# A change to a kernel

A Trainium2 kernel in Tile. Each change is traced through the code before it is run; then its result is given, and at the end why.

## The inputs

From the reference program:

~~~python
D_MODEL = 2048
BATCH = 1
SEQ = 256
DEPTH = 1
GRID_W = 64
CTX_LEN = 256
EPS = 1e-6
ATT_HEADS = 16
ATT_KV_HEADS = 4
ATT_GROUP = ATT_HEADS // ATT_KV_HEADS
ATT_HEAD_DIM = 128
ATT_WIDTH = ATT_HEADS * ATT_HEAD_DIM
ATT_KV_WIDTH = ATT_KV_HEADS * ATT_HEAD_DIM
WINDOW = 128
Q_BLOCK = 128
ROPE_BASE = 10000.0
HG_HEADS = 16
HG_EXPAND = 128
HG_HEAD_V = 128
HG_FDIM = HG_HEADS * HG_EXPAND
HG_VDIM = HG_HEADS * HG_HEAD_V
CHUNK = 64
LB_REST_INIT = 1.5
N_BRANCH = 2
OFF_ATT_Q = 0
OFF_ATT_K = OFF_ATT_Q + ATT_WIDTH
OFF_ATT_V = OFF_ATT_K + ATT_KV_WIDTH
OFF_ATT_G = OFF_ATT_V + ATT_KV_WIDTH
OFF_HG_Q = OFF_ATT_G + ATT_WIDTH
OFF_HG_FF = OFF_HG_Q + HG_FDIM
OFF_HG_FB = OFF_HG_FF + HG_FDIM
OFF_HG_I = OFF_HG_FB + HG_FDIM
OFF_HG_G = OFF_HG_I + HG_VDIM
OFF_MERGE = OFF_HG_G + HG_VDIM
IN_COLS = OFF_MERGE + N_BRANCH * D_MODEL
kernel_name = 'hybrid_hgrn2_swa_sink_block'
_drawn_inputs = setup_inputs
def setup_inputs(seed: int = 0) -> dict:
    key = jax.random.key(seed)
    ks = jax.random.split(key, 17)
    f32 = jnp.float32
    nrm = lambda k, shape: jax.random.normal(k, shape, dtype=f32)
    return {
        'x': nrm(ks[0], (BATCH, SEQ, D_MODEL)),
        'c': nrm(ks[1], (BATCH, D_MODEL)),
        'ctx': nrm(ks[2], (BATCH, CTX_LEN, D_MODEL)),
        'c_ctx': nrm(ks[3], (D_MODEL,)),
        'w_ada': nrm(ks[4], (DEPTH, D_MODEL, 3 * D_MODEL)) * (0.5 * D_MODEL ** -0.5),
        'b_ada': nrm(ks[5], (DEPTH, 3 * D_MODEL)) * 0.02,
        'norm_gain': 1.0 + 0.02 * nrm(ks[6], (DEPTH, D_MODEL)),
        'w_in': nrm(ks[7], (DEPTH, D_MODEL, IN_COLS)) * D_MODEL ** -0.5,
        'b_merge': nrm(ks[8], (DEPTH, N_BRANCH, D_MODEL)) * 0.02,
        'lb_logits_fwd': (0.1 * nrm(ks[9], (DEPTH + 1, HG_FDIM))).at[-1].add(LB_REST_INIT),
        'lb_logits_bwd': (0.1 * nrm(ks[10], (DEPTH + 1, HG_FDIM))).at[-1].add(LB_REST_INIT),
        'hgrn_norm_gain': 1.0 + 0.02 * nrm(ks[11], (DEPTH, HG_VDIM)),
        'w_o_hgrn': nrm(ks[12], (DEPTH, HG_VDIM, D_MODEL)) * HG_VDIM ** -0.5,
        'sink_logits': nrm(ks[13], (DEPTH, ATT_HEADS)) * 0.5,
        'w_o_attn': nrm(ks[14], (DEPTH, ATT_WIDTH, D_MODEL)) * ATT_WIDTH ** -0.5,
        'w_out': nrm(ks[15], (DEPTH, D_MODEL, D_MODEL)) * D_MODEL ** -0.5,
        'final_norm_gain': 1.0 + 0.02 * nrm(ks[16], (D_MODEL,)),
    }
def setup_inputs(seed=0):
    import zlib
    import numpy as np
    out = dict(_drawn_inputs(seed))
    spreads = {}
    factors = {'ctx': 6.502,
     'c_ctx': 3.121,
     'b_ada': 5.965,
     'norm_gain': 8.0,
     'b_merge': 21.596,
     'lb_logits_fwd': 2.936,
     'lb_logits_bwd': 2.984,
     'hgrn_norm_gain': 39.943,
     'sink_logits': 8.0,
     'final_norm_gain': 8.418}
    for name, (base, spread) in spreads.items():
        noise = np.random.default_rng([zlib.crc32(name.encode()), seed]).standard_normal(out[name].shape)
        drawn = base * np.exp(spread * noise) if base else spread * noise
        out[name] = jnp.asarray(drawn.astype(out[name].dtype))
    for name, factor in factors.items():
        out[name] = (out[name] * factor).astype(out[name].dtype)
    return out
~~~

## The kernel

This version passes the check below. Parts that the changes do not touch are left out, as marked.

~~~python
from contextlib import ExitStack
import concourse.bass as bass
import concourse.tile as tile
from concourse import mybir
from concourse._compat import with_exitstack
F32 = mybir.dt.float32
F32R = mybir.dt.float32r
U8 = mybir.dt.uint8
AF = mybir.ActivationFunctionType
ALU = mybir.AluOpType
PSUM = bass.MemoryType.PSUM
P = 128
D = 2048
T = 256
KT = D // P
HD = 128
EPS = 1e-6
NEG = -3.0e38
PRIO = 100000
C_Q, C_K, C_V, C_G = 0, 2048, 2560, 3072
C_HQ, C_FF, C_FB, C_HI, C_HG = 5120, 7168, 9216, 11264, 13312
C_MA, C_MB = 15360, 17408
K_ID = 0
K_COS = 128
K_SIN = K_COS + 2 * HD
K_TRI = K_SIN + 2 * HD
K_END = K_TRI + 2 * P
LEVELS = (1, 2, 4, 8, 16, 32, 64)
@with_exitstack
def block_kernel(ctx: ExitStack, tc: tile.TileContext, x, c, cx, c_ctx, w_ada, b_ada, norm_gain, w_in,
                 b_merge, lb_f, lb_b, hg_gain, w_oh, sink, w_oa, w_out, fin_gain, cst, msk, out):
    nc = tc.nc
# ... lines 33 to 38 stand in the diff
    ps = ctx.enter_context(pl("ps", 1, space=PSUM))
    def row_bcast(src, n):
        return bass.AP(src.tensor, src.offset, [[0, P], [1, n]])
    def wload(w, row0, nk, col0, ncol, rp=None):
        raw = (rp or wp).tile([P, 1024], F32, tag="raw", name="raw", bufs=8 if rp else 4)
        rv = raw[:, : len(col0) * nk * ncol].rearrange("p (g k c) -> p g k c", g=len(col0), k=nk)
        for g, co in enumerate(col0):
            nc.sync.dma_start(rv[:, g], w[row0: row0 + nk * P, co: co + ncol].rearrange("(k p) c -> p k c", p=P))
        return raw, rv
    def wchunk(w, row0, nk, col0, ncol):
        cl = col0 if isinstance(col0, tuple) else (col0,)
        raw, rv = wload(w, row0, nk, cl, ncol)
        h = wp.tile([P, 1024], F32R, tag="wh", name="wh", bufs=3)
        lo = wp.tile([P, 1024], F32R, tag="wl", name="wl", bufs=3)
        n = len(cl) * nk * ncol
        with tc.high_priority(PRIO):
            act.activation(h[:, :n], raw[:, :n], AF.Copy)
            dve.tensor_tensor(lo[:, :n], raw[:, :n], h[:, :n].bitcast(F32), op=ALU.subtract)
        parts = [(h[:, g * nk * ncol: (g + 1) * nk * ncol].rearrange("p (k c) -> p k c", k=nk),
                  lo[:, g * nk * ncol: (g + 1) * nk * ncol].rearrange("p (k c) -> p k c", k=nk)) for g in range(len(cl))]
# ... lines 59 to 65 left out
    def proj_tok_g(w, col0, src, toks, also=None):
        banks = [bank() for _ in toks]
        for k0 in range(0, KT, 2):
            h, lo = wchunk(w, k0 * P, 2, col0, 512)
            for i, t in enumerate(toks):
                for j in range(2):
                    mm3(banks[i], src(k0 + j, t), (h[:, j, :], lo[:, j, :]), k0 + j == 0, k0 + j == KT - 1)
            if also:
                also(k0)
            yield
        return banks
    def proj_tok(*a):
        g = proj_tok_g(*a)
        while True:
            try:
                next(g)
            except StopIteration as e:
                return e.value
    def proj_col_chunk(banks, ch, k0, ntok, nk=4, j0=0):
        h, lo = ch
        for i in range(2):
            cs = slice(i * P, (i + 1) * P)
            for j in range(j0, j0 + nk):
                kt = k0 + j
                mm3(banks[i][:, :ntok], (h[:, j, cs], lo[:, j, cs]), (xH[:, kt, :ntok], xL[:, kt, :ntok]),
                    kt == 0, kt == KT - 1)
    def proj_col(w, col0, ntok):
        banks = [bank() for _ in range(2)]
# ... lines 94 to 108 stand in the diff
        return f"al{turn[0] + 1}"
    def rstd_of(ss, n, rs):
        w = ss.shape[1]
        pool.tensor_scalar(rs, ss, 1.0 / n, EPS, op0=ALU.mult, op1=ALU.add)
        pool.tensor_tensor(rs, rs, mhalf[:, :w], op=ALU.pow)
# ... lines 114 to 143 stand in the diff
            cc = cg[:, k0 + j: k0 + j + 1]
            if k0 + j == 0:
                dve.tensor_scalar(acc, wr[:, j, :], cc, None, op0=ALU.mult)
            else:
                dve.scalar_tensor_tensor(acc, wr[:, j, :], cc, acc, op0=ALU.mult, op1=ALU.add)
    def gate_end(acc, g):
# ... lines 150 to 164 stand in the diff
            nc.scalar.dma_start(cs[:, :P], cst[:, :P])
            nc.sync.dma_start(crow[0:16, :], c.rearrange("o (r p) -> (o r) p", p=P))
            nc.sync.dma_start(crow[16:32, :], rv(c_ctx))
            nc.sync.dma_start(crow[32:48, :], rv(b_ada[4096:6144]))
            csig = st.tile([32, P], F32, name="csig")
            act.activation(csig, crow[:32], AF.Sigmoid)
            dve.tensor_tensor(crow[:32], csig, crow[:32], op=ALU.mult)
            tp = ps.tile([P, 512], F32, tag="tp", name="tp")
            pe.transpose(tp[:, :48], crow, ident[:48, :48])
# ... lines 174 to 196 stand in the diff
                else:
                    dve.scalar_tensor_tensor(junk, h, 1.0, h, op0=ALU.mult, op1=ALU.mult,
                                             accum_out=ssy[:, i, n: n + 1])
            dve.tensor_reduce(ssx[:, i: i + 1], ssy[:, i, :], mybir.AxisListType.X, ALU.add)
            rstd_of(ssx[:, i: i + 1], D, rsx[:, i: i + 1])
            for n in range(4):
                blk = X[:, i, n * 512: (n + 1) * 512]
                if n % 2:
                    act.activation(blk, blk, AF.Copy, scale=rsx[:, i: i + 1])
                else:
                    dve.tensor_scalar(blk, blk, rsx[:, i: i + 1], None, op0=ALU.mult)
            for n in range(4):
                blk = X[:, i, n * 512: (n + 1) * 512]
                tk = bank("tk")
                for q in range(4):
                    pe.transpose(tk[:, q * P: (q + 1) * P], blk[:, q * P: (q + 1) * P], ident)
                if n % 2:
# ... lines 214 to 238 stand in the diff
            dve.tensor_tensor(lm, l4[:, :, 0, :], l4[:, :, 1, :], op=ALU.max)
            for r in range(2):
                dve.tensor_tensor(le[:, :, r, :], l4[:, :, r, :], lm, op=ALU.subtract)
            act.activation(le, le, AF.Exp)
            dve.tensor_tensor(lm, le[:, :, 0, :], le[:, :, 1, :], op=ALU.add)
            dve.reciprocal(lm, lm)
            dve.tensor_tensor(lbc[:, 0:2, :], le[:, :, 0, :], lm, op=ALU.mult)
            dve.tensor_scalar(lbc[:, 2:4, :], lbc[:, 0:2, :], -1.0, 1.0, op0=ALU.mult, op1=ALU.add)
        def first_pieces(first, kts):
            for kt in kts:
                if kt % 2 == 0:
                    chs["p"] = wchunk(w_in, kt * P, 2, (C_FF, C_FB), 256)
                if kt % 4 == 0:
                    chs["q"] = wchunk(w_in, kt * P, 4, C_FF + 256, 256)
                proj_col_chunk(first[0], chs["p"][0], kt - kt % 2, 512, 1, kt % 2)
                yield
                proj_col_chunk(first[1], chs["p"][1], kt - kt % 2, 512, 1, kt % 2)
# ... lines 256 to 301 stand in the diff
        h0 = 4 * g + 2 * p
        hs = slice(2 * p * HD, (2 * p + 2) * HD)
        A = hp.tile([P, 4, 512], F32, tag="A", name="A")
        X2 = hp.tile([P, 2048], F32, tag="X2", name="X2")
        E = X2[:, :1024].rearrange("p (d h t) -> p d h t", d=2, h=2)
        qk = hp.tile([P, 2, 512], F32, tag="qk", name="qk")
        qT, ksum = qk[:, 0, :], qk[:, 1, :]
        so = hp.tile([P, 2, 512], F32, tag="so", name="so")
        Kmt = hp.tile([P, 2, 512], F32, tag="Km", name="Kmt")
        def v3(ap):
            return ap.rearrange("p (h t) -> p h t", h=2)
        for d in range(2):
            act.activation(v3(A[:, 3 * d, :]), F[d][:, :, 0:T], AF.Identity, scale=-1.0, bias=1.0)
        for i in range(2):
            pool.memset(E[:, 0, i, T - 1: T], 1.0)
            pool.memset(E[:, 1, i, 0:1], 1.0)
            fa = F[0][:, i, T + 1: 512]
            ea = E[:, 0, i, 0: T - 1]
            rev = lambda a: bass.AP(a.tensor, a.offset + T - 2, [list(a.ap[0]), [-1, T - 1]])
            dve.tensor_tensor_scan(rev(ea), rev(fa), zeros[:, : T - 1], 1.0, ALU.mult, ALU.add)
# ... lines 322 to 326 left out
            tw = ps.tile([P, 512], F32, tag="tp", name="tw")
# ... lines 328 to 340 left out
        for i in range(2):
            sg = base.tile([P, 512], F32, tag="sm", name="sgq", bufs=3)
# ... lines 343 to 349 left out
        for a in range(4):
            for c in range(2):
                sl = slice(a * P + 64 * c, a * P + 64 * c + 64)
                pe.matmul(dg[64 * c: 64 * c + 64, sl], ksum[:, sl], qT[:, sl], start=True, stop=True,
                          tile_position=(0, 64 * c))
# ... lines 355 to 365 left out
        while b <= 128:
            al = ps.tile([P, 512], F32, tag=alt(), name="al")
            if b < 128:
                Km = Kmt[:, LEVELS.index(b) % 2, :]
                act.activation(Km.rearrange("p (n two b) -> p n two b", two=2, b=b), mix(0, 3, 0, 512, b), AF.Copy)
                for a in range(4):
                    for c in range(2):
# ... lines 373 to 375 left out
                        if b < 64:
                            o = o.rearrange("p (n two b) -> p n two b", two=2, b=b)
                            mv = mix(1, 1, t0, 64, b)
                        else:
                            mv = A[:, 2 - c, t0: t0 + 64]
# ... lines 381 to 410 left out
            else:
                for a0, par, f in ((0, 0, odd), (2, 1, even)):
                    av = A[:, a0: a0 + 2, :].rearrange("p a (n two b) -> p a n two b", two=2, b=b)[:, :, :, par, :]
                    if b == 128 and a0 == 0:
                        dve.tensor_tensor(av[:, 1], av[:, 1], f[:, 1].unsqueeze(2).to_broadcast([P, n2, b]),
                                          op=ALU.mult)
                    elif b == 128:
                        dve.tensor_tensor(av[:, 0], av[:, 0], f[:, 0].unsqueeze(2).to_broadcast([P, n2, b]),
                                          op=ALU.mult)
                    else:
                        dve.tensor_tensor(av, av, f.unsqueeze(3).to_broadcast([P, 2, n2, b]), op=ALU.mult)
                if b < 128:
                    dve.tensor_tensor(Tn, even, odd, op=ALU.mult)
            Tcur = Tn
            toff += 2 * n2
            b *= 2
        ob = ps.tile([P, 2, 2, HD], F32, tag="o", name="ob")
        for t in range(2):
            tq = slice(t * P, (t + 1) * P)
            for i in range(2):
                o = ob[:, t, i, :]
                hv = slice((2 * p + i) * HD, (2 * p + i + 1) * HD)
                ht = slice(i * T + t * P, i * T + (t + 1) * P)
                pe.matmul(o, AT[:, 2 * i + t, :], v[:, t, hv], start=True, stop=False)
# ... lines 435 to 441 stand in the diff
            for i in range(2):
                act.activation(ot[:, t, i, :], ob[:, t, i, :], AF.Square, accum_out=ss[:, 2 * t + i: 2 * t + i + 1])
        rstd_of(ss, HD, rs)
        for t in range(2):
            for i in range(2):
                dve.scalar_tensor_tensor(ot[:, t, i, :], ob[:, t, i, :], rs[:, 2 * t + i: 2 * t + i + 1],
                                         gate[:, t, (2 * p + i) * HD: (2 * p + i + 1) * HD],
                                         op0=ALU.mult, op1=ALU.mult)
        to = ps.tile([P, 2, 2, HD], F32, tag="tp", name="to")
        for i in range(2):
            for t in range(2):
                pe.transpose(to[:, i, t, :], ot[:, t, i, :], ident)
        for i in range(2):
            h = h0 + i
            gc = cols[:, 112 + h: 113 + h]
            tv = to[:, i].rearrange("p t v -> p (t v)")
            act.activation(bH[:, h, :], tv, AF.Copy, scale=gc)
            dve.scalar_tensor_tensor(bL[:, h, :], tv, gc, bH[:, h, :].bitcast(F32), op0=ALU.mult, op1=ALU.subtract)
# ... lines 460 to 487 stand in the diff
                    act.activation(sg, bg[t], AF.Sigmoid)
                    dve.tensor_tensor(gate[:, t, :], bg[t], sg, op=ALU.mult)
# ... lines 490 to 496 stand in the diff
        return bH[:, kt, sl], bL[:, kt, sl]
    y = [None] * 4
    def merge_gate(bm, n, row, dst):
        bb = biases.pop((row, n), None)
        if bb is None:
            bb = bias_row(row, n)
        for t in range(2):
            dve.tensor_tensor(dst[:, t, :], bm[t], bb, op=ALU.add)
            act.activation(dst[:, t, :], dst[:, t, :], AF.Sigmoid)
    def part_a(n):
        by = proj_tok(w_oh, n * 512, b_st, range(2))
        for t in range(2):
# ... lines 509 to 516 stand in the diff
    for n in range(1, 4):
        part_a(n)
    XH, XL = xH[:, :, T:], xL[:, :, T:]
    def k_mov(j):
        return XH[:, 2 * j: 2 * j + 2, :], XL[:, 2 * j: 2 * j + 2, :]
    def v_st(kt, j):
        r, co = 8 + 2 * kt + j // 2, (j % 2) * HD
        return XH[:, r, co: co + HD], XL[:, r, co: co + HD]
    def split(dh, dl, src, **kw):
        act.activation(dh, src, AF.Copy, **kw)
# ... lines 527 to 536 stand in the diff
            dve.tensor_tensor(dst, src.rearrange("p (h d) -> p h d", h=4), cos, op=ALU.mult)
            tmp = base.tile([P, 4, 2, 2, 32], F32, tag="bb", name="rt", bufs=2)
            sv = src.rearrange("p (h a s d) -> p h a s d", h=4, a=2, s=2)
            sn = cs[:, K_SIN + t * HD: K_SIN + (t + 1) * HD].rearrange("p (a s d) -> p a s d", a=2, s=2)
            for s in range(2):
                dve.tensor_tensor(tmp[:, :, :, s, :], sv[:, :, :, 1 - s, :],
                                  sn[:, :, s, :].unsqueeze(1).to_broadcast([P, 4, 2, 32]), op=ALU.mult)
            tf = tmp.rearrange("p h a s d -> p h (a s d)")
            dve.tensor_tensor(dst, dst, tf, op=ALU.add)
        bk = proj_tok(w_in, C_K, x_st, range(4))
        kr = at.tile([P, 4, 4, HD], F32, tag="A", name="kr")
        for t in range(4):
            if t < 2:
                rope(kr[:, t], bk[t], t)
            else:
                act.activation(kr[:, t], bk[t].rearrange("p (h d) -> p h d", h=4), AF.Copy)
        bv = proj_tok(w_in, C_V, x_st, range(4))
        for t in range(4):
            rows = slice(8 + 2 * t, 10 + 2 * t)
            split(XH[:, rows, :], XL[:, rows, :], bv[t].rearrange("p (r c) -> p r c", r=2))
        def keys():
            for t in range(4):
                tk = ps.tile([P, 512], F32, tag="tp", name="tkk")
                for j in range(4):
                    pe.transpose(tk[:, j * P: (j + 1) * P], kr[:, t, j, :], ident)
                dst = [X[:, t // 2: 8: 2, (t % 2) * P: (t % 2 + 1) * P] for X in (XH, XL)]
                split(dst[0], dst[1], tk.rearrange("p (j t) -> p j t", j=4))
                yield
        def group_in(j, st):
            bq = yield from proj_tok_g(w_in, C_Q + 512 * j, x_st, range(2))
            def turn_q(t):
                qr = base.tile([P, 4, HD], F32, tag="bb", name="qr", bufs=2)
                rope(qr, bq[t], t)
                yield
                tk = ps.tile([P, 512], F32, tag="tp", name="tkq")
                for i in range(4):
                    pe.transpose(tk[:, i * P: (i + 1) * P], qr[:, i, :], ident)
                qh, ql = [X[:, t].rearrange("p h t -> p (h t)") for X in st["q"]]
                act.activation(qh, tk, AF.Copy, scale=HD ** -0.5)
                dve.scalar_tensor_tensor(ql, tk, HD ** -0.5, qh.bitcast(F32), op0=ALU.mult, op1=ALU.subtract)
# ... lines 577 to 583 stand in the diff
                    proj_col_chunk(bg, wchunk(w_in, k0 * P, 4, C_G + 512 * j + 256 * hf, 256), k0, T)
                    yield
                    if (hf, k0) == (0, 4):
                        next(turning[0], None)
                    if (hf, k0) == (0, 0):
                        next(turning[1])
                    if (hf, k0) == (0, 12):
                        next(turning[1], None)
                for i in range(2):
                    sg = base.tile([P, 512], F32, tag="bb", name="sga", bufs=2)
                    act.activation(sg[:, :T], bg[i][:, :T], AF.Sigmoid)
                    dve.tensor_tensor(st["g"][:, 2 * hf + i, :], bg[i][:, :T], sg[:, :T], op=ALU.mult)
        def attend(sts):
            prs, pTs = {}, {}
            def scores(n):
                j, t, i = n // 8, n // 4 % 2, n % 4
                h = 4 * j + i
                sc = ps.tile([P, 512], F32, tag=alt(), name="sc")
# ... lines 602 to 608 stand in the diff
                pr = base.tile([P, 512], F32, tag="sm", name="pr", bufs=3)
                act.activation(pr, sc, AF.Exp, bias=mx[:, 1:2], accum_out=mx[:, 2:3])
                act.activation(mx[:, 3:4], sk[:, h: h + 1], AF.Exp, bias=mx[:, 1:2])
                dve.tensor_tensor(mx[:, 2:3], mx[:, 2:3], mx[:, 3:4], op=ALU.add)
                dve.reciprocal(mx[:, 2:3], mx[:, 2:3])
                act.activation(pr, pr, AF.Copy, scale=mx[:, 2:3])
                prs[n] = pr
            def turned(n):
                i = n % 4
                if i == 0:
                    pTs[n // 4] = [at.tile([P, 4, 4, P], F32R, tag=tg, name="pT") for tg in ("A", "X2")]
                pT = pTs[n // 4]
                tk = ps.tile([P, 4, P], F32, tag="tp", name="tkp")
                for q in range(4):
                    pe.transpose(tk[:, q, :], prs[n][:, q * P: (q + 1) * P], ident)
# ... lines 624 to 630 left out
                br = base.tile([P, 4, P], F32, tag="bb", name="br", bufs=2)
# ... lines 632 to 635 left out
            for n in range(35):
# ... lines 637 to 639 left out
                yield
                with tc.high_priority(2 * PRIO):
# ... lines 642 to 645 left out
                yield
        def run(g):
            for _ in g:
                pass
        def weave(g, filler, n):
            for _ in g:
                for _ in range(n):
                    next(filler, None)
            run(filler)
        def gates_b(n):
            sgb[n] = yield from proj_tok_g(w_in, C_MB + n * 512, x_st, range(2))
        def fill(sts):
# ... lines 658 to 664 stand in the diff
        sts = [{} for _ in range(4)]
        weave(keys(), group_in(0, sts[0]), 2)
        weave(attend(sts), fill(sts), 1)
    xv = [at.tile([P, D], F32, tag=tg, name="xv") for tg in ("A", "X2")]
    fg = [at.tile([P, 1024], F32, tag=tg, name="fg") for tg in Q_TAGS[0]]
    gt = [at.tile([P, 1024], F32, tag=tg, name="gt") for tg in Q_TAGS[1]]
    for t in range(2):
        nc.sync.dma_start(xv[t], x[t * P: (t + 1) * P, :])
        nc.sync.dma_start(fg[t], row_bcast(fin_gain[t * 1024: (t + 1) * 1024], 1024))
    def part_b(n):
        by = proj_tok(w_oa, n * 512, b_st, range(2))
        for t in range(2):
            yt = base.tile([P, 512], F32, tag="sm", name="yt", bufs=3)
            dve.tensor_tensor(yt, by[t], sgb[n][:, t, :], op=ALU.mult)
            dve.tensor_tensor(y[n][:, t, :], y[n][:, t, :], yt, op=ALU.add)
            tk = ps.tile([P, 4, P], F32, tag="tp", name="tky")
            for i in range(4):
                pe.transpose(tk[:, i, :], y[n][:, t, i * P: (i + 1) * P], ident)
            ks = slice(4 * n, 4 * n + 4)
            split(XH[:, ks, t * P: (t + 1) * P], XL[:, ks, t * P: (t + 1) * P], tk)
# ... lines 685 to 691 stand in the diff
            sgb[n + 2] = proj_tok(w_in, C_MB + (n + 2) * 512, x_st, range(2))
    def y_st(kt, t):
        sl = slice(t * P, (t + 1) * P)
        return XH[:, kt, sl], XL[:, kt, sl]
    ones = base.tile([P, 512], F32, tag="sm", name="ones", bufs=3)[:, :P]
    pool.memset(ones, 1.0)
    for n in range(4):
        pg = ps.tile([P, 512], F32, tag="o", name="pg")
        dg = base.tile([P, 4, P], F32, tag="bb", name="dgm", bufs=2)
        for q in range(4):
# ... lines 702 to 708 stand in the diff
        cl = slice(c0, c0 + width)
        ch = slice(c0 % 1024, c0 % 1024 + width)
        ht = base.tile([P, 512], F32, tag="bb", name="ht", bufs=2)[:, :width]
        dve.tensor_tensor(ht, bo, gt[c0 // 1024][:, ch], op=ALU.mult)
        dve.tensor_tensor(xv[t][:, cl], xv[t][:, cl], ht, op=ALU.add)
        sq = base.tile([P, 512], F32, tag="sm", name="fsq", bufs=3)[:, :width]
        act.activation(sq, xv[t][:, cl], AF.Square, accum_out=ssf[:, t, slot: slot + 1])
        if gain:
            dve.tensor_tensor(xv[t][:, cl], xv[t][:, cl], fg[c0 // 1024][:, ch], op=ALU.mult)
    for n in range(3):
        bo = proj_tok(w_out, n * 512, y_st, range(2))
        for t in range(2):
            settle(t, bo[t], n * 512, 512, n)
    bo = [bank() for _ in range(2)]
    for k0 in range(0, KT, 4):
        h, lo = wchunk(w_out, k0 * P, 4, D - 512, 256)
        for t in range(2):
            for j in range(4):
                mm3(bo[t][:, :256], y_st(k0 + j, t), (h[:, j, :], lo[:, j, :]), k0 + j == 0, k0 + j == KT - 1)
    for k0 in range(0, KT, 4):
        raw, _ = wload(w_out, k0 * P, 4, (D - 256,), 256)
        rv = raw.rearrange("p (k c) -> p k c", k=4)
# ... lines 731 to 736 left out
        be = bank()
        for kt in range(KT):
# ... lines 739 to 755 left out
def _constants():
    import numpy as np
    cst = np.zeros((P, K_END), np.float32)
    cst[:, K_ID: K_ID + P] = np.eye(P, dtype=np.float32)
    tok = np.arange(T)
    row, col = (tok // 64).astype(np.float32), (tok % 64).astype(np.float32)
# ... lines 762 to 776 left out
def kernel(**inputs):
# ... lines 778 to 781 left out
    cst, msk = _constants()
# ... lines 783 to 801 left out
~~~

## The check

Each version is built for the chip and then run in the instruction-level simulator with its race detector on. The run must end, and the outputs must be finite and agree with the reference within bounds. A version can fail by a data race, a semaphore race, a deadlock, NaN or inf, wrong values, a read of memory that it has not written, or a refusal by the build. The simulator fills memory that was never written with NaN and refuses most reads of bytes that still belong to an earlier tile. Tile gives a tile its slot at its first write; tiles of one tag take their slots in the order in which the code first writes them, while other ready work may be reordered; a deadlock over slots is found when the kernel is built.

## Change 1, to the kernel above

~~~diff
--- before.py
+++ after.py
@@ -33,6 +33,9 @@
     pe, act, dve, pool = nc.tensor, nc.scalar, nc.vector, nc.gpsimd
     def pl(name, bufs=1, **kw):
         return tc.tile_pool(name=name, bufs=bufs, **kw)
+    few = ctx.enter_context(pl("few", side="right"))
+    fp = ctx.enter_context(pl("fp", side="right"))
+    pad = ctx.enter_context(pl("pad"))
     base = ctx.enter_context(pl("base"))
     wp = ctx.enter_context(pl("wp"))
     pj = ctx.enter_context(pl("pj", 4, space=PSUM))
@@ -94,15 +97,15 @@
         for k0 in range(0, KT, 4):
             proj_col_chunk(banks, wchunk(w, k0 * P, 4, col0, 256), k0, ntok)
         return banks
-    cs = base.tile([P, K_END], F32, name="cs")
+    cs = few.tile([P, K_END], F32, name="cs")
     ident = cs[:, K_ID: K_ID + P]
-    mk = base.tile([P, 8, P], U8, name="mk")
-    mhalf = base.tile([P, 8], F32, name="mhalf")
+    mk = pad.tile([P, 8, P], U8, name="mk")
+    mhalf = pad.tile([P, 8], F32, name="mhalf")
     pool.memset(mhalf, -0.5)
     xH = base.tile([P, KT, 512], F32R, tag="xH", name="xH")
     xL = base.tile([P, KT, 512], F32R, tag="xL", name="xL")
-    cols = base.tile([P, P], F32, name="cols")
-    lbc = base.tile([P, 4, 16], F32, name="lbc")
+    cols = pad.tile([P, P], F32, name="cols")
+    lbc = pad.tile([P, 4, 16], F32, name="lbc")
     turn = [0]
     def alt():
         turn[0] ^= 1
@@ -114,30 +117,28 @@
     def x_st(kt, t):
         sl = slice(t * P, (t + 1) * P)
         return xH[:, kt, sl], xL[:, kt, sl]
-    def ada(k, rp, cT):
+    def contract(lhs, load, w, rp):
         pa = ps.tile([P, 512], F32, tag="al1", name="pa")
+        n = w // P
         for k0 in range(0, KT, 4):
-            for kk in range(k0, k0 + 4, 2):
-                raw = rp.tile([P, 2, 2, 256], F32, tag="raw", name="raw", bufs=8)
-                for s in range(2):
-                    co = s * D + k * P
-                    nc.sync.dma_start(raw[:, s], w_ada[kk * P: (kk + 2) * P, co: co + 256].rearrange(
-                        "(k p) c -> p k c", p=P))
-                for j in range(2):
-                    g = kk - k0 + j
-                    pe.matmul(pa[32 * g: 32 * g + 32, :].rearrange("p (s c) -> p s c", s=2), cT[:, kk + j, :],
-                              raw[:, :, j, :], start=k0 == 0, stop=k0 == KT - 4, tile_position=(0, 32 * g))
+            mv = []
+            for g in range(4):
+                if g == len(mv):
+                    mv += load(k0 + g)
+                pe.matmul(pa[32 * g: 32 * g + 32, :w], lhs[:, k0 + g, :], mv[g], start=k0 == 0, stop=k0 == KT - 4,
+                          tile_position=(0, 32 * g))
             yield
-        part = rp.tile([P, 512], F32, tag="part", name="part", bufs=2)
-        act.activation(part, pa, AF.Copy)
+        part = base.tile([P, 512], F32, tag="bb", name="part", bufs=2)
+        act.activation(part[:, :w], pa[:, :w], AF.Copy)
         yield
         tq = ps.tile([P, 512], F32, tag="tp", name="tq")
-        for q in range(4):
+        for q in range(n):
             pe.transpose(tq[:, q * P: (q + 1) * P], part[:, q * P: (q + 1) * P], ident)
         red = rp.tile([P, 4, 2], F32, tag="red", name="red", bufs=2)
-        dve.tensor_reduce(red, tq.rearrange("p (q g r) -> p q r g", q=4, g=4)[:, :, 0:2, :],
-                          mybir.AxisListType.X, ALU.add)
-        return red
+        with tc.high_priority(2 * PRIO):
+            dve.tensor_reduce(red[:, :n], tq[:, :w].rearrange("p (q g r) -> p q r g", q=n, g=4)[:, :, 0:2, :],
+                              mybir.AxisListType.X, ALU.add)
+        return red[:, :n]
     def gate_chunk(acc, g, k0):
         wr = wload(w_ada, k0 * P, 2, (4096 + 512 * g,), 512)[1][:, 0]
         for j in range(2):
@@ -150,15 +151,20 @@
         tq = ps.tile([P, 512], F32, tag="tp", name="tqg")
         for q in range(4):
             pe.transpose(tq[:, q * P: (q + 1) * P], acc[:, q * P: (q + 1) * P], ident)
-        red = base.tile([P, 4], F32, tag="redg", name="redg")
+        red = pad.tile([P, 4], F32, tag="redg", name="redg")
         dve.tensor_reduce(red, tq.rearrange("p (q k) -> p q k", q=4), mybir.AxisListType.X, ALU.add)
         gv = gcol[:, 4 * g: 4 * g + 4]
         dve.tensor_tensor(gv, red, gv, op=ALU.add)
-    cg = base.tile([P, KT], F32, name="cg")
-    gcol = base.tile([P, KT], F32, name="gcol")
+    cg = pad.tile([P, KT], F32, name="cg")
+    gcol = few.tile([P, KT], F32, name="gcol")
+    biasF = few.tile([P, 6, 2], F32, name="biasF")
+    raw_f = [fp.tile([P, 2, 512], F32, tag=tg, name="rawf", bufs=nb) for tg, nb in (("F0", 2), ("F1", 1), ("F0", 2))]
     with pl("st", reuse_waits="tile") as st:
         cT = st.tile([P, KT, 32], F32, name="cT")
-        rows = st.tile([P, P], F32, name="rows")
+        shT = st.tile([P, KT, 32], F32, name="shT")
+        X = st.tile([P, 4, D], F32, name="X")
+        rows = st.tile([48, P], F32, name="rows")
+        rows2 = st.tile([80, P], F32, name="rows2")
         crow = st.tile([48, P], F32, name="crow")
         rv = lambda a: a.rearrange("(r p) -> r p", p=P)
         with tc.high_priority(3 * PRIO):
@@ -174,23 +180,23 @@
             dve.tensor_copy(gcol, tp[:, 32:48])
             dve.tensor_copy(cg, tp[:, 0:16])
             pool.memset(cT, 0.0)
+            pool.memset(shT, 0.0)
             dve.tensor_copy(cT[:, :, 0:2], tp[:, :32].rearrange("p (i k) -> p k i", i=2))
-        X = st.tile([P, 4, D], F32, name="X")
         nc.scalar.dma_start(rows[0:32, :], b_ada[0:4096].rearrange("(r p) -> r p", p=P))
         nc.scalar.dma_start(rows[32:48, :], rv(norm_gain))
-        nc.scalar.dma_start(rows[48:80, :], lb_f.rearrange("d (r p) -> (d r) p", p=P))
-        nc.scalar.dma_start(rows[80:112, :], lb_b.rearrange("d (r p) -> (d r) p", p=P))
-        nc.scalar.dma_start(rows[112:128, :], rv(hg_gain))
+        nc.scalar.dma_start(rows2[0:32, :], lb_f.rearrange("d (r p) -> (d r) p", p=P))
+        nc.scalar.dma_start(rows2[32:64, :], lb_b.rearrange("d (r p) -> (d r) p", p=P))
+        nc.scalar.dma_start(rows2[64:80, :], rv(hg_gain))
         tp = ps.tile([P, 512], F32, tag="tp", name="tp")
-        pe.transpose(tp[:, :P], rows, ident)
-        dve.tensor_copy(cols, tp[:, :P])
+        pe.transpose(tp[:, :48], rows, ident[:48, :48])
+        dve.tensor_copy(cols[:, :48], tp[:, :48])
         dve.tensor_scalar(cols[:, 16:32], cols[:, 16:32], 1.0, None, op0=ALU.add)
         ssx = st.tile([P, 4], F32, name="ssx")
         ssy = st.tile([P, 4, 4], F32, name="ssy")
         rsx = st.tile([P, 4], F32, name="rsx")
         def turn_x(i):
             for n in range(4):
-                junk = st.tile([P, 512], F32, tag="junk", name="junk", bufs=4)
+                junk = base.tile([P, 512], F32, tag="sm", name="junk", bufs=3)
                 h = X[:, i, n * 512: (n + 1) * 512]
                 if n % 2:
                     act.activation(junk, h, AF.Square, accum_out=ssy[:, i, n: n + 1])
@@ -214,25 +220,45 @@
                     act.activation(blk, tk, AF.Copy)
                 else:
                     dve.tensor_copy(blk, tk)
-        mod = st.tile([P, 2, KT, 2], F32, name="mod")
-        def modulation(k):
-            red = yield from ada(k, st, cT)
-            bcol = cols[:, :32].rearrange("p (s k) -> p s k", s=2)[:, :, k: k + 2].unsqueeze(3).to_broadcast([P, 2, 2, 2])
-            ngc = cols[:, 32 + k: 34 + k].unsqueeze(2).to_broadcast([P, 2, 2])
-            mv = mod[:, :, k: k + 2, :]
+        scl = st.tile([P, KT, 2], F32, name="scl")
+        def modulation(s, k, n):
+            w = n * P
+            def load(kt):
+                return [m[0] for m in columns(w_ada, kt, 1024 // w, (s * D + k * P,), w)]
+            red = yield from contract(cT, load, w, st)
+            bcol = cols[:, 16 * s + k: 16 * s + k + n].unsqueeze(2).to_broadcast([P, n, 2])
             with tc.high_priority(2 * PRIO):
-                dve.tensor_tensor(mv, red.rearrange("p (s k) r -> p s k r", s=2), bcol, op=ALU.add)
-                dve.tensor_tensor(mv[:, 1], mv[:, 1], ngc, op=ALU.mult)
-        def modulate(kt):
+                if s == 0:
+                    dve.tensor_tensor(shT[:, k: k + n, 0:2], red, bcol, op=ALU.add)
+                else:
+                    mv = scl[:, k: k + n, :]
+                    dve.tensor_tensor(mv, red, bcol, op=ALU.add)
+                    ngc = cols[:, 32 + k: 32 + k + n].unsqueeze(2).to_broadcast([P, n, 2])
+                    dve.tensor_tensor(mv, mv, ngc, op=ALU.mult)
+        def columns(w, kt, nk, col0, ncol):
+            rv_ = wload(w, kt * P, nk, col0, ncol, st)[1]
+            return [[rv_[:, g, j, :] for g in range(len(col0))] for j in range(nk)]
+        def halves(t):
+            return [t[:, i * T: (i + 1) * T].rearrange("p (a t) -> p a t", a=2) for i in range(2)]
+        def scaled(kt):
+            with tc.high_priority(2 * PRIO):
+                for i, (h, lo) in enumerate(zip(halves(xH[:, kt, :]), halves(xL[:, kt, :]))):
+                    xv_ = X[:, 2 * i: 2 * i + 2, kt * P: (kt + 1) * P]
+                    sc = scl[:, kt, i: i + 1]
+                    act.activation(h, xv_, AF.Copy, scale=sc)
+                    dve.scalar_tensor_tensor(lo, xv_, sc, h.bitcast(F32), op0=ALU.mult, op1=ALU.subtract)
+        def shifted(kt):
             xm = base.tile([P, 512], F32, tag="sm", name="xm", bufs=3)
             with tc.high_priority(2 * PRIO):
-                for i in range(2):
+                for i, m in enumerate(halves(xm)):
                     xv_ = X[:, 2 * i: 2 * i + 2, kt * P: (kt + 1) * P]
-                    dve.tensor_scalar(xm[:, i * T: (i + 1) * T].rearrange("p (a t) -> p a t", a=2), xv_,
-                                      mod[:, 1, kt, i: i + 1], mod[:, 0, kt, i: i + 1], op0=ALU.mult, op1=ALU.add)
+                    dve.tensor_scalar(m, xv_, scl[:, kt, i: i + 1], shT[:, kt, i: i + 1], op0=ALU.mult, op1=ALU.add)
                 act.activation(xH[:, kt, :], xm, AF.Copy)
                 dve.tensor_tensor(xL[:, kt, :], xm, xH[:, kt, :].bitcast(F32), op=ALU.subtract)
         def bounds():
+            tb = ps.tile([P, 512], F32, tag="tp", name="tp")
+            pe.transpose(tb[:, :80], rows2, ident[:80, :80])
+            dve.tensor_copy(cols[:, 48:128], tb[:, :80])
             l4 = cols[:, 48:112].rearrange("p (d r h) -> p d r h", d=2, r=2)
             lm = st.tile([P, 2, 16], F32, name="lm")
             le = st.tile([P, 2, 2, 16], F32, name="le")
@@ -256,46 +282,104 @@
                 yield
                 proj_col_chunk(first[2], chs["q"], kt - kt % 4, 512, 1, kt % 4)
                 yield
+        def shift_bias(cols0, w, q0):
+            nk = 1024 // (w * len(cols0))
+            def load(kt):
+                rv_ = wload(w_in, kt * P, nk, cols0, w, st)[1]
+                return [rv_[:, :, j, :] if len(cols0) > 1 else rv_[:, 0, j, :] for j in range(nk)]
+            n = w * len(cols0) // P
+            red = yield from contract(shT, load, w * len(cols0), st)
+            dve.tensor_copy(biasF[:, q0: q0 + n, :], red)
+        def take(g, n):
+            for _ in range(n):
+                next(g, None)
+        def then(*gs):
+            for g in gs:
+                yield from g
+                yield
+        UNITS = ((0, 2), (2, 4), (6, 4), (10, 4), (14, 2))
         chs = {}
         with tc.manual_schedule(engines={mybir.EngineType.PE, mybir.EngineType.SP}):
             for i in range(4):
                 nc.sync.dma_start(X[:, i, :], (x if i < 2 else cx)[(i % 2) * P: (i % 2 + 1) * P, :])
             for i in range(4):
                 turn_x(i)
-            for _ in modulation(0):
+            for _ in modulation(1, *UNITS[0]):
                 pass
             first = [(bank(), bank()), (bank(), bank()),
                      tuple(ps.tile([P, 512], F32, tag=tg, name="pf") for tg in ("o", "al2"))]
-            for u in range(0, KT, 2):
-                for kt in (u, u + 1):
-                    modulate(kt)
-                after = modulation(u + 2) if u + 2 < KT else iter(())
-                done = 0
-                for i, _ in enumerate(first_pieces(first, (u, u + 1))):
-                    while done < 6 * (i + 1) // 4:
-                        next(after, None)
-                        done += 1
-                if u == 2:
+            shift = then(*[modulation(0, 4 * u, 4) for u in range(3)])
+            plan = {0: ((1, 1, 2), (2, 1, 2), (3, 1, 1), (4, 1, 1)),
+                    1: ((2, 1, 2), (5, 1, 2), (6, 1, 1), (7, 1, 1), (9, 0, 2)),
+                    2: ((2, 1, 2), (5, 1, 2), (6, 1, 1), (7, 1, 1), (9, 0, 2), (11, 0, 1)),
+                    3: ((1, 0, 2), (3, 1, 2), (5, 1, 2), (6, 1, 1), (7, 1, 1), (9, 0, 2), (11, 0, 2)),
+                    4: ((1, 0, 2), (3, 0, 2), (4, 0, 1), (5, 0, 9))}
+            for u, (k, n) in enumerate(UNITS):
+                for kt in range(k, k + n):
+                    scaled(kt)
+                after = modulation(1, *UNITS[u + 1]) if u + 1 < len(UNITS) else iter(())
+                for i, _ in enumerate(first_pieces(first, range(k, k + n))):
+                    for at_, which, steps in plan[u]:
+                        if at_ == i:
+                            take(after if which else shift, steps)
+                take(after, 9)
+                if u == 1:
                     bounds()
-        nc.scalar.dma_start(cs[:, P:], cst[:, P:])
+            take(shift, 99)
+            for kt in range(12):
+                shifted(kt)
+            for b3, dst in zip(first, raw_f):
+                for i in range(2):
+                    if i:
+                        dve.tensor_copy(dst[:, i, :], b3[i])
+                    else:
+                        act.activation(dst[:, i, :], b3[i], AF.Copy)
+            last = modulation(0, 12, 4)
+            add = then(shift_bias((C_FF, C_FB), 256, 0), shift_bias((C_FF + 256,), 256, 4))
+            hi = proj_tok_g(w_in, C_HI, x_st, range(4))
+            for k0 in range(0, KT, 2):
+                next(hi)
+                if k0 < 4:
+                    take(last, 2)
+                elif k0 < 8:
+                    take(last, 1)
+                else:
+                    take(add, 3)
+                if k0 == 6:
+                    take(last, 9)
+                    for kt in range(12, KT):
+                        shifted(kt)
+            try:
+                next(hi)
+            except StopIteration as e:
+                bv0 = e.value
+            take(add, 99)
+            nc.sync.dma_start(cs[:, P:], cst[:, P:])
         mkf = wp.tile([P, 1024], F32, tag="raw", name="mkf", bufs=4)
         nc.sync.dma_start(mkf, msk)
         dve.tensor_copy(mk.rearrange("p a b -> p (a b)"), mkf)
     biases = {}
-    def bias_row(row, n):
+    def bias_row(row, n, late=None):
         bb = base.tile([P, 512], F32, tag="bb", name="bb", bufs=2)
+        if late is not None:
+            pool.tensor_copy(bb[:, 0:1], late)
         nc.gpsimd.dma_start(bb, row_bcast(b_merge[row: row + 1, n * 512: (n + 1) * 512], 512))
         return bb
     hp = ctx.enter_context(pl("hg", reuse_waits="tile"))
     bH = hp.tile([P, KT, T], F32R, name="bH")
     bL = hp.tile([P, KT, T], F32R, name="bL")
-    zero = hp.tile([P, 1], F32, name="zero")
+    zero = few.tile([P, 1], F32, name="zero")
     pool.memset(zero, 0.0)
     zeros = zero.to_broadcast([P, T])
-    def forget(banks, d, h0, F):
+    def forget(banks, d, h0, F, bias=None):
         for i in range(2):
             sg = base.tile([P, 512], F32, tag="sm", name="sg", bufs=3)
-            act.activation(sg, banks[i], AF.Sigmoid)
+            if bias is None:
+                act.activation(sg, banks[i], AF.Sigmoid)
+            else:
+                for r in range(2):
+                    ts = slice(r * T, (r + 1) * T)
+                    act.activation(sg[:, ts], F[:, i, ts], AF.Sigmoid, bias=biasF[:, bias + i, r: r + 1])
             dve.tensor_scalar(F[:, i, :], sg, lbc[:, 2 + d, h0 + i: h0 + i + 1],
                               lbc[:, d, h0 + i: h0 + i + 1], op0=ALU.mult, op1=ALU.add)
     def pair(g, p, v, vc, gate, F, banks_q):
@@ -435,7 +519,7 @@
                 pe.matmul(o, AT[:, 4 + 2 * i + (1 - t), :], v[:, 1 - t, hv], start=False, stop=False)
                 pe.matmul(o, A[:, 2, ht], S[:, 0, i, :], start=False, stop=False)
                 pe.matmul(o, A[:, 1, ht], S[:, 1, i, :], start=False, stop=True)
-        srs = hp.tile([P, 8], F32, tag="ss", name="ss", bufs=2)
+        srs = few.tile([P, 8], F32, tag="ss", name="ss", bufs=2)
         ss, rs = srs[:, :4], srs[:, 4:]
         ot = so[:, 1, :].rearrange("p (t h v) -> p t h v", t=2, h=2)
         for t in range(2):
@@ -460,28 +544,27 @@
     for g in range(4):
         for p in range(2):
             h0 = 4 * g + 2 * p
-            F = [None if h0 == 2 and d == 0 else
-                 hp.tile([P, 2, 512], F32, tag=f"F{d}", name=f"F{d}", bufs=2 - d) for d in range(2)]
-            if g == 0 and p == 0:
-                F1 = hp.tile([P, 2, 512], F32, tag="F0", name="F1", bufs=2)
-                forget(first[0], 0, h0, F[0])
-                forget(first[1], 1, h0, F[1])
-                forget(first[2], 0, h0 + 2, F1)
+            if h0 == 0:
+                F = raw_f[:2]
+                forget(None, 0, 0, F[0], 0)
+                forget(None, 1, 0, F[1], 2)
+                forget(None, 0, 2, raw_f[2], 4)
             else:
-                if h0 == 2:
-                    F[0] = F1
-                else:
+                F = [raw_f[2] if h0 == 2 and d == 0 else
+                     fp.tile([P, 2, 512], F32, tag=f"F{d}", name=f"F{d}", bufs=2 - d) for d in range(2)]
+                if h0 > 2:
                     forget(proj_col(w_in, C_FF + h0 * HD, 512), 0, h0, F[0])
                 forget(proj_col(w_in, C_FB + h0 * HD, 512), 1, h0, F[1])
             if p == 0:
-                acc = hp.tile([P, 2, 512], F32, tag="acc", name="acc")[:, 0, :]
-                bv = proj_tok(w_in, C_HI + 512 * g, x_st, range(4), lambda k0: gate_chunk(acc, g, k0))
+                acc = fp.tile([P, 2, 512], F32, tag="acc", name="acc")[:, 0, :]
+                also = lambda k0: gate_chunk(acc, g, k0)
+                bv = proj_tok(w_in, C_HI + 512 * g, x_st, range(4), also) if g else bv0
                 v = hp.tile([P, 2, 512], F32, tag="v", name="v")
                 vc = hp.tile([P, 2, 512], F32, tag="vc", name="vc")
                 for t in range(4):
                     act.activation((v if t < 2 else vc)[:, t % 2, :], bv[t], AF.Copy)
+                bg = proj_tok(w_in, C_HG + 512 * g, x_st, range(2), None if g else also)
                 gate_end(acc, g)
-                bg = proj_tok(w_in, C_HG + 512 * g, x_st, range(2))
                 gate = hp.tile([P, 2, 512], F32, tag="gate", name="gate")
                 for t in range(2):
                     sg = base.tile([P, 512], F32, tag="sm", name="sgg", bufs=3)
@@ -490,7 +573,7 @@
             banks_q = proj_col(w_in, C_HQ + h0 * HD, T)
             if h0 == 14:
                 for n in range(2):
-                    biases[0, n] = bias_row(0, n)
+                    biases[0, n] = bias_row(0, n, F[0][:, 0, 0:1])
             pair(g, p, v, vc, gate, F, banks_q)
     def b_st(kt, t):
         sl = slice(t * P, (t + 1) * P)
@@ -509,8 +592,9 @@
             dve.tensor_tensor(y[n][:, t, :], by[t], y[n][:, t, :], op=ALU.mult)
     for n in range(4):
         bm = proj_tok(w_in, C_MA + n * 512, x_st, range(2))
-        y[n] = (hp.tile([P, 2, 512], F32, tag="F0", name="y", bufs=2) if n < 2 else
-                hp.tile([P, 2, 512], F32, tag=("F1", "vc")[n - 2], name="y"))
+        y[n] = (fp.tile([P, 2, 512], F32, tag="F0", name="y", bufs=2) if n < 2 else
+                fp.tile([P, 2, 512], F32, tag="F1", name="y") if n == 2 else
+                hp.tile([P, 2, 512], F32, tag="vc", name="y"))
         merge_gate(bm, n, 0, y[n])
         if n == 2:
             part_a(0)
@@ -527,10 +611,13 @@
         dve.tensor_tensor(dl, src, dh.bitcast(F32), op=ALU.subtract)
     sgb = {}
     Q_TAGS = (("v", "qk"), ("gate", "so"))
-    G_TAGS = ("Km", "acc")
+    G_TAGS = ((hp, "Km"), (fp, "acc"))
+    def gt_tile(j, shape, name):
+        po, tg = G_TAGS[j % 2]
+        return po.tile(shape, F32, tag=tg, name=name)
     at = hp
     with tc.manual_schedule(engines={mybir.EngineType.PE}):
-        sk = at.tile([P, 16], F32, name="sk")
+        sk = few.tile([P, 16], F32, name="sk")
         nc.gpsimd.dma_start(sk, row_bcast(sink, 16))
         def rope(dst, src, t):
             cos = cs[:, K_COS + t * HD: K_COS + (t + 1) * HD].unsqueeze(1).to_broadcast([P, 4, HD])
@@ -577,7 +664,7 @@
             turning = [turn_q(t) for t in range(2)]
             next(turning[0])
             st["q"] = [at.tile([P, 2, 4, P], F32R, tag=tg, name="qTa") for tg in Q_TAGS[j % 2]]
-            st["g"] = at.tile([P, 4, T], F32, tag=G_TAGS[j % 2], name="ga")
+            st["g"] = gt_tile(j, [P, 4, T], "ga")
             for hf in range(2):
                 bg = [bank() for _ in range(2)]
                 for k0 in range(0, KT, 4):
@@ -602,7 +689,7 @@
                 mm3(sc.rearrange("p (a k) -> p a k", a=2), [X[:, t, i, :] for X in sts[j]["q"]], k_mov(j), True, True)
                 mt = sc[:, (1 - t) * P: (2 - t) * P]
                 tri = cs[:, K_TRI + t * P: K_TRI + (t + 1) * P]
-                mx = at.tile([P, 4], F32, tag="mx", name="mx", bufs=4)
+                mx = few.tile([P, 4], F32, tag="mx", name="mx", bufs=4)
                 dve.tensor_tensor(mt, mt, tri, op=ALU.add)
                 dve.tensor_reduce(mx[:, 0:1], sc, mybir.AxisListType.X, ALU.max)
                 dve.tensor_scalar(mx[:, 1:2], mx[:, 0:1], sk[:, h: h + 1], -1.0, op0=ALU.max, op1=ALU.mult)
@@ -658,7 +745,7 @@
             for j in range(1, 4):
                 yield from group_in(j, sts[j])
             yield from gates_b(0)
-            sg0 = hp.tile([P, 2, 512], F32, tag=G_TAGS[0], name="sgb")
+            sg0 = gt_tile(0, [P, 2, 512], "sgb")
             merge_gate(sgb[0], 0, 1, sg0)
             sgb[0] = sg0
             yield from gates_b(1)
@@ -685,7 +772,7 @@
     for n in range(4):
         part_b(n)
         if n < 3:
-            sgn = at.tile([P, 2, 512], F32, tag=G_TAGS[(n + 1) % 2], name="sgb")
+            sgn = gt_tile(n + 1, [P, 2, 512], "sgb")
             merge_gate(sgb[n + 1], n + 1, 1, sgn)
             sgb[n + 1] = sgn
         if n < 2:
@@ -702,7 +789,7 @@
             dve.tensor_scalar(dg[:, q, :], ident, gcol[:, 4 * n + q: 4 * n + q + 1], None, op0=ALU.mult)
         pe.matmul(pg, ones, dg.rearrange("p q c -> p (q c)"), start=True, stop=True)
         act.activation(gt[n // 2][:, (n % 2) * 512: (n % 2 + 1) * 512], pg, AF.Copy)
-    fin = at.tile([P, 14], F32, name="fin")
+    fin = few.tile([P, 14], F32, name="fin")
     ssf = fin[:, :10].rearrange("p (t n) -> p t n", t=2)
     rsf = fin[:, 10:12]
     def settle(t, bo, c0, width, slot, gain=True):
~~~

### Trace

1. Hunks in order.
   - New pools `few` and `fp` (right side) and `pad`.
   - `cs`, `mk`, `mhalf`, `cols`, `lbc` move pools.
   - `ada` becomes `contract`: PSUM tag `al1` for `pa`, tag `tp` for `tq`, `part` in `bb`, `red` in the caller's pool.
   - `redg`, `cg`, `gcol` move; `biasF` and three `raw_f` tiles are new.
   - `st` gains `shT` and `rows2`; `rows` shrinks to 48 rows; `junk` goes to tag `sm`; `mod` becomes `scl` plus `shT`.
   - `modulation(s, k, n)` handles one half; `modulate` splits into `scaled` and `shifted`; `bounds` does its own transpose.
   - `shift_bias`, `take`, `then`, `UNITS` and `plan` are new and drive the first phase. The first HI projection moves inside it.
   - `bias_row` takes `late`; `forget` takes `bias`.
   - The group loop uses `raw_f` and `bv0`. `y`, `ga`, `sgb`, `ss`, `sk`, `mx`, `fin` change pools.

2. Does SBUF hold while `st` is open? Bytes per partition from the printed lines:
   - `base`: xH and xL 65536, `sm` 6144, `bb` 4096, giving 75776.
   - `wp`: 16384 + 12288 + 12288 = 40960.
   - `few`: `cs` 3584 (896 columns) and small tiles, about 4064.
   - `fp`: F0 8192, F1 4096, acc 4096, giving 16384.
   - `pad`: 1024 + 512 + 256 + small, about 1920.
   - `st`: X 32768, raw 8 × 4096 = 32768, cT and shT 4096, three row tiles 1536, csig 512, small tiles about 700, giving about 72384.
   The sum is about 211488 against about 212,800 (about 208 KiB). About 1.3 KB remains, so the printed tiles fit, barely. Tiles in omitted lines cannot be counted.

3. Is the new algebra right? `scaled` stores X·scl in xH and xL. The three `first` projections therefore lack shift·W. `shift_bias` contracts `shT` with columns (C_FF, C_FB) into `biasF` 0..3, and with C_FF+256 into 4..5. `forget` reads offsets 0, 2, 4 with r selecting token half 0 or 1. `mv` is [P, 2, 256] for g=0,1, and the flattened order q is FF0, FF1, FB0, FB1. That matches the offsets. For the second call w=256, n=2. The values agree.

4. `contract` against its output view: `pa[32*g: 32*g+32, :w]` is 2-D while `mv[g]` for two columns is `rv_[:, :, j, :]`, 3-D [P,2,256]. Both have 512 elements per partition. Whether the builder accepts unlike free shapes is not shown; this stays a small risk of refusal.

5. Row groups: `rows` has 48 rows and `rows2` has 80, filled 0:32, 32:64, 64:80. `ident[:80,:80]` and `cols[:, 48:128]` agree. `bounds` writes `cols[:, 48:128]` before reading `cols[:, 48:112]`. That closes.

6. Count of generator steps. One `modulation` has four yields in the k0 loop (0, 4, 8, 12) and one after `part`. The sixth `next` does transposes and reduction and ends. Under `then`, that sixth step ends on the extra yield, so the seventh starts the next modulation. `pa = ps.tile(..., tag="al1")` runs at the first step, and step 1 holds its first write. The last access of `pa` is the activation in step 5.

7. How many `al1` slots exist? `ps = ctx.enter_context(pl("ps", 1, space=PSUM))`, so one. `first` holds the four `pj` banks plus `o` and `al2`; `tp` is the remaining printed `ps` tag here. So `al1` admits one open `pa` at a time. Can `after` and `shift` be open together?

8. Run the plan.
   - u=0: (k,n)=(0,2), 2 × 3 = 6 pieces, i=0..5. `after`=modulation(1,2,4) gets 2+2+1+1 = 6 steps at i=1..4 and finishes. `shift` has not started.
   - u=1: (2,4), 12 pieces, i=0..11. `after`=modulation(1,6,4) gets 2 at i=2, 2 at i=5, 1 at 6, 1 at 7: done. Then `(9, 0, 2)`: which=0, so `take(shift, 2)`. It takes steps 1 and 2: `pa` of modulation(0,0,4), call it S0, receives the k0=0 and k0=4 matmuls. `take(after, 9)` touches only the finished `after`. `bounds()` uses `tp`. Nothing advances `shift`.
   - u=2: `after`=modulation(1,10,4). At i=2, `(2, 1, 2)` opens its own `pa`, A3, tag `al1`, and issues its k0=0 matmuls. S0 still lacks k0=8, k0=12 and its copy. Those come only at `(9, 0, 2)` and `(11, 0, 1)` of u=2.

9. Could Tile release S0 earlier, or put S0's rest first? A slot is released after all accessors of the tile, and S0's include the k0=8 and k0=12 matmuls and the `part` activation. A3's first matmul must wait for that slot. The loop sits under `tc.manual_schedule(engines={PE, SP})`, so PE instructions keep code order. On PE, A3's first matmul stands before S0's k0=8 matmuls. A3 waits for S0's release, and S0's release waits for matmuls queued behind A3. That is a cycle.

10. Does a different reading of the plan's tuple avoid it? `for at_, which, steps in plan[u]` and `take(after if which else shift, steps)` fix the meaning: 0 is `shift`. The same overlap recurs at u=3. Step 6 of `shift` ends S0 and step 7 opens modulation(0,4,4) at i=1, and `(3, 1, 2)` then opens modulation(1,14,2). So the overlap is structural and does not rest on an off-by-one.

11. Remaining places, briefly. In the HI phase `last` gets 2+2+1+1 = 6 steps by k0=6, then `shifted(12..15)` comes before HI's kt=12. `add` begins at k0=8 after `last` is closed; 12 steps cover both shift_bias calls. `hi` takes the four `pj` banks freed by the copies into `raw_f`. `shifted(kt)` overwrites xH after all `first` matmuls, an overlap Tile tracks. The `acc` accumulator with `also` on the HG projection at g=0 covers k0=0..14 before `gate_end`. These close.

12. Weighing. The single-slot overlap on `al1` in step 8 is certain on every schedule, since PE order is pinned, and slot deadlocks are found at build. The thin SBUF margin and the shape mismatch of step 4 are only possible refusals. The forecast is a deadlock over the `al1` slot, met at u=2, piece 2.

Verdict before the run: it deadlocks (chance of passing: 5 in 100).

### Result

The version deadlocked.

~~~text
DeadlockException: Deadlock detected!
Tile raw_751 (needed by I-752, InstDMACopy from kernel.py::49) is waiting for a slot of tag 'raw' (without tag= or offset=, a tile's tag is its name) of pool 'st' (bufs=8); all of that tag's slots are held by raw_653, raw_657, raw_661, raw_665, raw_687, raw_691, raw_695, raw_699.
Tile pa_652 (needed by I-655, InstMatmult from kernel.py::128) is waiting for a slot of tag 'al1' of pool 'ps' (bufs=1); all of that tag's slots are held by pa_569.
Tile wh_712 (needed by I-714, InstActivation from kernel.py::58) is waiting for a slot of tag 'wh' (without tag= or offset=, a tile's tag is its name) of pool 'wp' (bufs=3); all of that tag's slots are held by wh_530, wh_630, wh_706.
If the tiles on a line above must be live at the same time, raise bufs= for their tag or give some of them another tag.
  line 885, in kernel: with tile.TileContext(nc, schedule_with_timeline_sim=True) as tc:
~~~

## Trying a fix

Step 8 found this fault: `pa_652` is the scale `pa` of u=2, and `pa_569`, opened by `(9, 0, 2)` of u=1, holds the only `al1` slot. The `raw` and `wh` lines queue behind it. With the printed PSUM tags full, each shift contraction must close before the next `after` opens.

~~~diff
--- before.py
+++ after.py
@@ -311,8 +311,8 @@
             shift = then(*[modulation(0, 4 * u, 4) for u in range(3)])
             plan = {0: ((1, 1, 2), (2, 1, 2), (3, 1, 1), (4, 1, 1)),
-                    1: ((2, 1, 2), (5, 1, 2), (6, 1, 1), (7, 1, 1), (9, 0, 2)),
-                    2: ((2, 1, 2), (5, 1, 2), (6, 1, 1), (7, 1, 1), (9, 0, 2), (11, 0, 1)),
-                    3: ((1, 0, 2), (3, 1, 2), (5, 1, 2), (6, 1, 1), (7, 1, 1), (9, 0, 2), (11, 0, 2)),
-                    4: ((1, 0, 2), (3, 0, 2), (4, 0, 1), (5, 0, 9))}
+                    1: ((2, 1, 2), (5, 1, 2), (6, 1, 1), (7, 1, 1), (8, 0, 2), (9, 0, 2), (10, 0, 1), (11, 0, 1)),
+                    2: ((2, 1, 2), (5, 1, 2), (6, 1, 1), (7, 1, 1), (8, 0, 2), (9, 0, 2), (10, 0, 1), (11, 0, 1)),
+                    3: ((2, 1, 2), (5, 1, 2), (6, 1, 1), (7, 1, 1), (8, 0, 2), (9, 0, 2), (10, 0, 1), (11, 0, 1)),
+                    4: ()}
             for u, (k, n) in enumerate(UNITS):
                 for kt in range(k, k + n):
~~~

In u=1, 2 and 3 `after` takes its six steps by piece 7, and `shift` takes exactly six at pieces 8 to 11, so one `pa` is open at a time. The eighteen steps finish all three shift modulations before u=4, and `last` and `add` already run in turn. No tile or byte is added. What may still show is a fault that the deadlock hid: the unlike matmul shapes, or a left-out line. Chance of passing: 80 in 100.

The patched version passed the check.

The run confirms that closing every shift contraction before the next `after` opens removes the deadlock, and that no further fault was hidden; the patched version was not run on a chip. It cures the fault for the check: one `pa` is open at a time, and all sums stay. It gives up the interleaving of shift steps with u=4's six pieces, and with the early pieces of u=3. The four plan rows were tested only together.

## Why change 1 failed

The deciding rule is that a contraction must not be suspended before its last matmul while another opens. It comes from the one slot of `al1` and from `manual_schedule`, which pins PE and SP to code order; the last matmuls of the suspended contraction then stand behind the wait of the new one, and its copy, which would free the slot, needs those matmuls. The copy itself is on the Scalar engine, which is not pinned. Before the change `ada` was driven by one generator at a time, and its six steps ended by the fourth of a unit's six pieces, before the next modulation was made.

On a chip. The build stops while the instructions are being ordered, so no program exists and nothing reaches a chip.

The trace in hindsight. Steps 8 and 9 decided it. Step 10's second overlap, at u=3, stands in the failing plan too, and the patched version removes both. Step 3 holds. Step 9 left out the second blockage, on the SP side: the scale contraction's 4 × 2 = 8 loads fill the eight `raw` slots of `st`, and the waiting tile is likely the first contraction's k0=8 load. The other counts hold: six steps per contraction, and twelve for `add`. The patched version keeps the pools and views, so it settles the doubts of steps 2 and 4: the space suffices and the 2-D output with a 3-D operand is accepted.

To carry over. When generators that share a one-slot PSUM tag are interleaved by a step table under a pinned PE order, count the steps from each tile's first write to the last instruction on a pinned engine that its release needs, and check that none is suspended in between when another opens. A last read on an engine that is not pinned may be ordered ahead of the new tile's first write, if nothing else holds it back.
